# A change to a kernel

A Trainium2 kernel in Tile. Each change is traced through the code before it is run; then its result is given, and at the end why.

## The inputs

From the reference program:

~~~python
D_MODEL = 4096
BATCH = 1
SEQ = 256
DEPTH = 1
HEAD_DIM = 128
DILATED_GROUPS = ((128, 1), (512, 4), (2048, 16))
N_GROUPS = len(DILATED_GROUPS)
HEADS_PER_GROUP = D_MODEL // 512
N_HEADS = HEADS_PER_GROUP * N_GROUPS
QKV_WIDTH = N_HEADS * HEAD_DIM
ATTN_WIDTH = HEADS_PER_GROUP * HEAD_DIM
FOURIER_WIDTH = D_MODEL // 2
FOURIER_GROUPS = 8
FOURIER_GROUP_DIM = FOURIER_WIDTH // FOURIER_GROUPS
N_BRANCHES = 2
ROPE_THETA = 10000.0
NORM_EPS = 1e-6
NEG_INF = -1e30
IN_SPLITS = (QKV_WIDTH, QKV_WIDTH, QKV_WIDTH, ATTN_WIDTH, FOURIER_WIDTH, FOURIER_WIDTH, N_BRANCHES * D_MODEL)
IN_WIDTH = sum(IN_SPLITS)
kernel_name = "hybrid_dilated_attn_fnet_gated_block"
_drawn_inputs = setup_inputs
def setup_inputs(seed: int = 0) -> dict:
    key = jax.random.key(seed)
    ks = jax.random.split(key, 9)
    f32 = jnp.float32
    x = jax.random.normal(ks[0], (BATCH, SEQ, D_MODEL), f32)
    norm_gain = 1.0 + 0.02 * jax.random.normal(ks[1], (DEPTH, D_MODEL), f32)
    w_in = jax.random.normal(ks[2], (DEPTH, D_MODEL, IN_WIDTH), f32) * D_MODEL ** -0.5
    gate_bias = 0.01 * jax.random.normal(ks[3], (DEPTH, N_BRANCHES * D_MODEL), f32)
    w_branch_attn = jax.random.normal(ks[4], (DEPTH, ATTN_WIDTH, D_MODEL), f32) * ATTN_WIDTH ** -0.5
    w_branch_fourier = jax.random.normal(ks[5], (DEPTH, FOURIER_WIDTH, D_MODEL), f32) * FOURIER_WIDTH ** -0.5
    w_out = jax.random.normal(ks[6], (DEPTH, D_MODEL, D_MODEL), f32) * D_MODEL ** -0.5
    final_norm_gain = 1.0 + 0.02 * jax.random.normal(ks[7], (D_MODEL,), f32)
    return {"x": x, "norm_gain": norm_gain, "w_in": w_in, "gate_bias": gate_bias,
            "w_branch_attn": w_branch_attn, "w_branch_fourier": w_branch_fourier,
            "w_out": w_out, "final_norm_gain": final_norm_gain}
def setup_inputs(seed=0):
    import zlib
    import numpy as np
    out = dict(_drawn_inputs(seed))
    spreads = {}
    factors = {'norm_gain': 8.0, 'gate_bias': 41.931, 'final_norm_gain': 7.981}
    for name, (base, spread) in spreads.items():
        noise = np.random.default_rng([zlib.crc32(name.encode()), seed]).standard_normal(out[name].shape)
        drawn = base * np.exp(spread * noise) if base else spread * noise
        out[name] = __import__('jax').numpy.asarray(drawn.astype(out[name].dtype))
    for name, factor in factors.items():
        out[name] = (out[name] * factor).astype(out[name].dtype)
    return out
~~~

## The kernel

This version passes the check below. Parts that the changes do not touch are left out, as marked.

~~~python
from contextlib import ExitStack
import numpy as np
import concourse.bass as bass
import concourse.tile as tile
from concourse import mybir
from concourse._compat import with_exitstack
from concourse.masks import make_identity
F32 = mybir.dt.float32
F32R = mybir.dt.float32r
AF = mybir.ActivationFunctionType
ALU = mybir.AluOpType
AX = mybir.AxisListType
PSUM = bass.MemoryType.PSUM
P = 128
D = 4096
SEQ = 256
NT = SEQ // P
KT = D // P
CW = 512
DH = 128
HPG = 8
NG = 3
HC = CW // DH
KEYS = ((0, 256), (256, 384), (384, 512))
# ... lines 25 to 37 stand in the diff
Q0, K0, V0, ZA0, U0, ZF0, G0 = 0, 3072, 6144, 9216, 10240, 12288, 14336
class InOrder:
    def __init__(self, tc, engine):
        self.tc, self.engine = tc, engine
    def __getattr__(self, name):
        f = getattr(self.engine, name)
# ... lines 44 to 49 stand in the diff
        self.gen, self.urgent, self.after = gen, urgent, list(after)
        self.run(now)
    def run(self, now):
        try:
            self.cost, delay = next(self.gen)
        except StopIteration:
            return False
        self.ready = now + delay
        return True
@with_exitstack
def hybrid_block(ctx: ExitStack, tc: tile.TileContext, x, norm_gain, w_in, gate_bias, w_attn,
                 w_four, w_out, final_gain, rope, mask, dft, out):
    nc = tc.nc
    x = x[0]
    w_in, w_attn, w_four, w_out = w_in[0], w_attn[0], w_four[0], w_out[0]
    pe, dve, act, sp = (InOrder(tc, e) for e in (nc.tensor, nc.vector, nc.scalar, nc.sync))
    def pool(stack, name, bufs=1, **kw):
        return stack.enter_context(tc.tile_pool(name=name, bufs=bufs, **kw))
    const = pool(ctx, "const")
    wpool = pool(ctx, "wpool")
    lhs = pool(ctx, "lhs")
    small = pool(ctx, "small", bufs=4)
    ps_mm = pool(ctx, "ps_mm", space=PSUM)
    ps_s = pool(ctx, "ps_s", bufs=2, space=PSUM)
    ps_t = pool(ctx, "ps_t", bufs=2, space=PSUM)
    dram = pool(ctx, "dram", space=bass.MemoryType.DRAM)
    ident = const.tile([P, P], F32, name="ident")
    make_identity(nc, ident)
    idle = const.tile([P, 1], F32, name="idle")
# ... lines 79 to 84 stand in the diff
        t = Task(task, urgent, clock.now, after)
        if urgent:
            tasks.insert(sum(u.urgent for u in tasks), t)
        else:
# ... lines 89 to 102 stand in the diff
                others += 1
                if others > ABREAST:
                    break
            if any(u in tasks for u in t.after):
                continue
            while t.ready <= clock.now and (t.cost <= clock.credit or clock.credit >= CAP):
                clock.credit -= t.cost
                if not t.run(clock.now):
                    tasks.remove(t)
                    break
    def split(src, hi, lo):
        act.activation(hi, src, AF.Copy)
        dve.tensor_tensor(lo, src, hi.bitcast(F32), op=ALU.subtract)
    def rows(a, t, s):
        return a.rearrange("(m q) d -> q m d", q=2)[t, :, s]
    def blocks(a):
        return a.rearrange("p (b k) -> p b k", k=P)
    def rstd_of(out, ssq):
        for _ in rstd_stages(out, ssq):
            pass
    def rstd_stages(out, ssq):
        n = ssq.shape[1]
        var, std, r, t = (small.tile([P, n], F32, name=f"{v}{n}") for v in ("var", "std", "r", "nt"))
        dve.tensor_scalar(var, ssq, 1.0 / D, EPS, op0=ALU.mult, op1=ALU.add)
        yield 0.0, 1
# ... lines 128 to 130 left out
        if n == 1:
            dve.scalar_tensor_tensor(t, r, var, r, op0=ALU.mult, op1=ALU.mult)
# ... lines 133 to 135 left out
        dve.tensor_scalar(t, t, -0.5, 1.5, op0=ALU.mult, op1=ALU.add)
        dve.tensor_mul(out, r, t)
    def splitting(src, hi, lo):
        yield 0.0, 1
        act.activation(hi, src, AF.Copy)
        yield 0.06 + 0.00104 * src.free_size(), 1
        dve.tensor_tensor(lo, src, hi.bitcast(F32), op=ALU.subtract)
    def flip(dst, src, part=None):
        for i in range(0, P, 32) if part is None else [part * 32]:
            for j in range(0, P, 32):
                dve.transpose(dst[i:i + 32, :, j:j + 32], src[j:j + 32, :, i:i + 32])
    def flipped(dst, src):
        n = src.shape[1]
        for part in range(0, 4, 4 // n):
            yield 16 // n * (0.065 + 0.0345 * n), 0
            for p in range(part, part + 4 // n):
                flip(dst, src, p)
    turns = {}
    spare = []
    def turn(name, shape, dtype):
        n = turns[name] = turns.get(name, -1) + 1
        pools = [wpool] * 3 + (spare if name != "wt" else [])
        return pools[n % len(pools)].tile(shape, dtype, name=f"{name}{n % len(pools)}")
    def gemm(accs, hi, lo, w, c0, lag=0, during=None, loading=None, at=None):
        nk = w.shape[0] // P
        wv = w[:, c0:c0 + CW].rearrange("(k p) n -> p k n", p=P)
        wt = None
        steps = []
        def load(k):
            nonlocal wt
            if k >= nk:
                return
            if k % WG == 0:
                wt = turn("wt", [P, WG, CW], F32)
                n = WG if loading is None or k else WS
                for q in range(0, WG, n):
                    sp.dma_start(wt[:, q:q + n, :], wv[:, k + q:k + q + n, :])
                if loading is not None:
                    loading(k)
            wh = turn("wh", [P, WS, CW], F32R)
            wl = turn("wl", [P, WS, CW], F32R)
            split(wt[:, k % WG:k % WG + WS, :], wh, wl)
            steps.append((wh, wl))
        def multiply(i, j, t):
            if not 0 <= i < len(steps):
                return
            wh, wl = steps[i]
            k = i * WS + j
            a, b = hi[:, k, t * P:(t + 1) * P], lo[:, k, t * P:(t + 1) * P]
            pe.matmul(accs[t], a, wh[:, j, :], start=(k == 0), stop=False)
            pe.matmul(accs[t], a, wl[:, j, :], start=False, stop=False)
            pe.matmul(accs[t], b, wh[:, j, :], start=False, stop=(k == nk - 1))
        load(0)
        if during is not None:
            during(-WS)
        for i in range(nk // WS + lag):
            load((i + 1) * WS)
            if during is not None:
                during(i * WS)
            if at is not None and i == at[0]:
                at[1]()
            step()
            for j in range(WS):
                for t in range(NT):
                    multiply(i - lag * t, j, t)
    users = [[], []]
    def new_accs():
# ... lines 203 to 215 stand in the diff
    nc.gpsimd.dma_start(gr, norm_gain[0].rearrange("(k p) -> k p", p=P))
    XW = WG * P
    NX = D // XW
    xt = [[xp.tile([P, XW], F32, name=f"xt{t}{i}") for i in range(NX)] for t in range(NT)]
    def x_load(i):
        s = slice(i * XW, (i + 1) * XW)
        for t in range(NT):
            sp.dma_start(xt[t][i], rows(x, t, s))
    def x_loads(k):
        for i in {0: (1,), WG: (2,), 2 * WG: range(3, NX)}.get(k, ()):
            x_load(i)
    gc = xp.tile([P, KT], F32, name="gc")
    def gain_transposed():
        gt = ps_s.tile([P, CW], F32, name="sc")
        pe.transpose(gt[:, :KT], gr, ident[:KT, :KT])
        dve.tensor_copy(gc, gt[:, :KT])
    def x_transposed(k):
        pt = ps_t.tile([P, 2, SEQ], F32, name="pt")
        for j in range(2):
            for t in range(NT):
                pe.transpose(pt[:, j, t * P:(t + 1) * P], xt[t][(k + j) // WG][:, (k + j) % WG * P:((k + j) % WG + 1) * P], ident)
        if k == 0:
            gain_transposed()
        for j in range(2):
            g = gc[:, k + j:k + j + 1]
            act.activation(h_hi[:, k + j, :], pt[:, j, :], AF.Copy, scale=g)
            dve.scalar_tensor_tensor(h_lo[:, k + j, :], pt[:, j, :], g, h_hi[:, k + j, :].bitcast(F32),
                                     op0=ALU.mult, op1=ALU.subtract)
    XA = 4
    x_load(0)
    x_transposed(0)
    def x_ahead(k):
        if k + XA < KT:
            x_transposed(k + XA)
    xsq = xp.tile([P, NT, NX], F32, name="xsq")
    rstd_x = const.tile([P, NT], F32, name="rstd_x")
# ... lines 252 to 258 stand in the diff
        yield 1.0, 1
        ssq = small.tile([P, NT], F32, name="xssq")
        dve.reduce_sum(ssq, xsq, axis=AX.X)
        yield from rstd_stages(rstd_x, ssq)
    def silu(dst, ps, r):
        yield 0.0, 0
# ... lines 265 to 300 stand in the diff
        nc.gpsimd.dma_start(mask_t, mask.rearrange("(t p) k -> p t k", p=P))
        def rotated(accs, qT):
            m1s = []
            for t in range(NT):
                v = accs[t].rearrange("p (h d) -> p h d", h=HC)
                m1 = at.tile([P, HC, DH], F32, name="m1")
                m2 = at.tile([P, HC, DH], F32, name="m2")
                yield 1.5, 0
                dve.scalar_tensor_tensor(m1, v, rstd[t], rope_t[:, t, 0:1, :].to_broadcast([P, HC, DH]),
                                         op0=ALU.mult, op1=ALU.mult)
                for lo, hi in ((0, DH // 2), (DH // 2, DH)):
                    dve.scalar_tensor_tensor(m2[:, :, lo:hi], v[:, :, DH - hi:DH - lo], rstd[t],
                                             rope_t[:, t, 1:2, lo:hi].to_broadcast([P, HC, DH // 2]),
                                             op0=ALU.mult, op1=ALU.mult)
                yield 0.6, 0
                dve.tensor_add(m1, m1, m2)
                m1s.append(m1)
            for t in range(NT):
                yield from flipped(qT[:, :, t * P:(t + 1) * P], m1s[t])
        def values(accs, v):
            for t in range(NT):
                yield 0.0, 0
                act.activation(v[:, t, :], accs[t], AF.Copy, scale=rstd[t])
        def attend(half, j, t, qs, ks, vs):
            yield 0.1, 0
            sc = ps_s.tile([P, NS], F32, name="sc")
            for g, (c0, c1) in enumerate(KEYS):
                own = slice(0, SEQ) if g == 0 else slice(t * P, (t + 1) * P)
                pe.matmul(sc[:, c0:c1], qs[g][:, j, t * P:(t + 1) * P], ks[g][:, j, own], start=True, stop=True)
            yield 1.5, LEAD
            sm = at.tile([P, NS], F32, name="sm")
            dve.tensor_tensor(sm, sc, mask_t[:, t, :], op=ALU.add)
            mx = small.tile([P, 1], F32, name="mx")
            dve.reduce_max(mx, sm, axis=AX.X)
            nm = small.tile([P, 1], F32, name="nm")
            dve.tensor_scalar(nm, mx, -SCALE, None, op0=ALU.mult)
            den = small.tile([P, 1], F32, name="den")
            e = at.tile([P, NS], F32, name="pe")
            yield 0.0, 1
            act.activation(e, sm, AF.Exp, bias=nm, scale=SCALE, accum_out=den)
            yield 0.1, 1
            rden = small.tile([P, 1], F32, name="rden")
            dve.reciprocal(rden, den)
            eT = at.tile([P, 4, P], F32, name="pT")
            yield from flipped(eT, blocks(e))
            yield 0.0, 1
            po = ps_t.tile([P, CW], F32, name="pt")
            for b, (g, kt) in enumerate(((0, 0), (0, 1), (1, t), (2, t))):
                pe.matmul(po[:, :DH], eT[:, b, :], vs[g][:, kt, j * DH:(j + 1) * DH], start=(b == 0), stop=(b == 3))
            yield 0.3, LEAD
# ... lines 351 to 358 stand in the diff
                for name, c0, fill, shape in (("q", Q0, rotated, [P, HC, SEQ]), ("k", K0, rotated, [P, HC, SEQ]),
# ... lines 360 to 375 stand in the diff
    a_lo = br.tile([P, HPG, SEQ], F32R, name="a_lo")
# ... lines 377 to 384 stand in the diff
                    s = slice(2 * i, 2 * i + 2)
# ... lines 386 to 492 stand in the diff
        bp = pool(st, "bp", bufs=2)
        def scale_attn(ga, pa):
            for t in range(NT):
                yield 0.75, 0
                dve.tensor_mul(ga[:, t, 0, :], ga[:, t, 0, :], pa[t])
        def merge(c, ga, pf):
            for t in range(NT):
                yield 0.75, 0
                dve.tensor_mul(ga[:, t, 1, :], ga[:, t, 1, :], pf[t])
        def transpose(c, ga):
            for t in range(NT):
                m = bp.tile([P, CW], F32, name="m")
                yield 0.6, 0
                dve.tensor_add(m, ga[:, t, 1, :], ga[:, t, 0, :])
                mT = bp.tile([P, 4, P], F32, name="mT")
                yield from flipped(mT, blocks(m))
                yield from splitting(mT, m_hi[:, 4 * c:4 * c + 4, t * P:(t + 1) * P], m_lo[:, 4 * c:4 * c + 4, t * P:(t + 1) * P])
        before, merging = [], []
        for c in range(8):
            if c > 1:
                finish(before)
            before, ga = merging, bp.tile([P, NT, 2, CW], F32, name="ga")
            for i in range(2):
                nc.gpsimd.dma_start(ga[:, :, i, :], gates_d[:, :, i * D + c * CW:i * D + (c + 1) * CW].rearrange("t p n -> p t n"))
            accs = new_accs()
            gemm(accs, a_hi, a_lo, w_attn, c * CW)
            use(scale_attn(ga, accs))
            accs = new_accs()
            gemm(accs, y_hi, y_lo, w_four, c * CW)
            merging = [spawn(transpose(c, ga), False, use(merge(c, ga, accs)))]
        first = new_accs()
        gemm(first, m_hi, m_lo, w_out, 0, at=(10, lambda: finish(merging)))
    br_stack.close()
    with ExitStack() as st:
        op = pool(st, "op")
        RW = 2 * CW
        res = [[op.tile([P, RW], F32, name=f"res{t}{i}") for i in range(D // RW)] for t in range(NT)]
        parts = op.tile([P, NT, 8], F32, name="fparts")
        fgs = [op.tile([P, CW], F32, name=f"fg{c % 2}") for c in range(8)]
        more = [pool(st, f"spare{i}") for i in range(LAG - 1)]
        def add(c, accs):
            s = slice(c * CW, (c + 1) * CW)
            sp.dma_start(fgs[c], final_gain[None, s].to_broadcast([P, CW]))
            if c % 2 == 0:
                for t in range(NT):
                    sp.dma_start(res[t][c // 2], rows(x, t, slice(c * CW, c * CW + RW)))
            yield 0.0, 0
            for t in range(NT):
# ... lines 541 to 544 left out
                act.activation(junk, rt, AF.Square, accum_out=parts[:, t, c:c + 1])
                yield 0.6, 0
                dve.tensor_mul(rt, rt, fgs[c])
        def last(accs, t):
# ... lines 549 to 552 left out
            act.activation(junk, rt, AF.Square, accum_out=parts[:, t, 7:8])
            yield 1.0, 0
            ssq = small.tile([P, 1], F32, name="ssq")
            dve.reduce_sum(ssq, parts[:, t, :], axis=AX.X)
            r = small.tile([P, 1], F32, name="rstd_o")
            rstd_of(r, ssq)
            for n, (c0, c1) in enumerate(((0, 256), (256, 1024), (1024, 2048), (2048, 3072), (3072, 3584), (3584, 4096))):
                o = res[t][c0 // RW][:, c0 % RW:(c1 - 1) % RW + 1]
                if c0 == 7 * CW:
                    dve.scalar_tensor_tensor(o, o, r, fgs[7], op0=ALU.mult, op1=ALU.mult)
                elif n % 2:
                    act.activation(o, o, AF.Copy, scale=r)
                else:
                    dve.tensor_scalar(o, o, r, None, op0=ALU.mult)
                sp.dma_start(rows(out[0], t, slice(c0, c1)), o)
        use(add(0, first))
        for c in range(1, 7):
            accs = new_accs()
            if c == 6:
                spare.extend(more)
            gemm(accs, m_hi, m_lo, w_out, c * CW)
            use(add(c, accs))
        accs = new_accs()
        sp.dma_start(fgs[7], final_gain[None, 7 * CW:].to_broadcast([P, CW]))
        gemm(accs, m_hi, m_lo, w_out, 7 * CW, LAG, at=(KT // WS, lambda: finish([spawn(last(accs, 0))])))
        finish(list(tasks))
        finish([spawn(last(accs, 1))])
def _constants():
    pos = np.arange(SEQ)
    half = DH // 2
    inv = np.float32(10000.0) ** (-np.arange(half, dtype=np.float32) * np.float32(2.0 / DH))
    ang = (pos.astype(np.float32)[:, None] * inv.astype(np.float32)[None, :]).astype(np.float64)
    cos, sin = np.cos(ang), np.sin(ang)
    rope = np.stack([np.concatenate([cos, cos], 1), np.concatenate([-sin, sin], 1)], 1).astype(np.float32)
    order = np.arange(SEQ).reshape(P, NT).T.reshape(-1)
    d = pos[:, None] - pos[None, :]
# ... lines 589 to 598 stand in the diff
_OUTS = [((1, SEQ, D), "float32")]
def kernel(**inputs):
    import concourse.bacc as _bacc
    from concourse.bass_utils import run_bass_kernel_spmd as _run
    nc = _bacc.Bacc("TRN2", target_bir_lowering=False, num_devices=1)
    arrays, args = {}, []
    given = {name: np.ascontiguousarray(inputs[name]) for name in _INS} | _constants()
    for name, a in given.items():
        arrays[f"in_{name}_dram"] = a
        args.append(nc.dram_tensor(f"in_{name}_dram", a.shape, mybir.dt.from_np(a.dtype), kind="ExternalInput").ap())
    for i, (shape, dtype) in enumerate(_OUTS):
        args.append(nc.dram_tensor(f"out_{i}_dram", shape, mybir.dt.from_np(np.dtype(dtype)), kind="ExternalOutput").ap())
    with tile.TileContext(nc) as tc:
        hybrid_block(tc, *args)
    r = _run(nc, [arrays], core_ids=[0])
    return r.results[0]["out_0_dram"]
~~~

## The check

Each version is built for the chip and then run in the instruction-level simulator with its race detector on. The run must end, and the outputs must be finite and agree with the reference within bounds. A version can fail by a data race, a semaphore race, a deadlock, NaN or inf, wrong values, a read of memory that it has not written, or a refusal by the build. The simulator fills memory that was never written with NaN and refuses most reads of bytes that still belong to an earlier tile. Tile gives a tile its slot at its first write; tiles of one tag take their slots in the order in which the code first writes them, while other ready work may be reordered; a deadlock over slots is found when the kernel is built.

## Change 1, to the kernel above

~~~diff
--- before.py
+++ after.py
@@ -25,13 +25,14 @@
 NS = 512
 EPS = 1e-6
 SCALE = DH ** -0.5
-FW = SEQ // 4 + 1
+FW = P + 1
+UK = 16
 WG = 4
 WS = 2
 LAG = 5
-GA = 4
-GF = (), (8,), (9,), (10, 11, 12)
+GA = (1, 3)
 BUDGET = 1.35
+BUDGET_U = 0.9
 CAP = 1.5
 ABREAST = 2
 LEAD = 3
@@ -44,6 +45,7 @@
         return lambda *a, **k: self.tc.keep_in_program_order(f(*a, **k))
 class Clock:
     now = 0
+    budget = BUDGET
     credit = 0.0
 class Task:
     def __init__(self, gen, urgent, now, after):
@@ -79,6 +81,7 @@
     dve.memset(idle, 0.0)
     act.activation(idle, idle, AF.Copy)
     gates_d = dram.tile([NT, P, 2 * D], F32, name="gates_d")
+    y_d = dram.tile([NT, P, 4 * CW], F32, name="y_d")
     tasks = []
     clock = Clock()
     def spawn(task, urgent=True, after=()):
@@ -89,14 +92,14 @@
             tasks.append(t)
         return t
     def finish(these):
-        while any(t in tasks for t in these):
-            for t in list(these):
-                finish(t.after)
-                if t in tasks and not t.run(clock.now):
+        for t in list(these):
+            finish(t.after)
+            while t in tasks:
+                if not t.run(clock.now):
                     tasks.remove(t)
     def step():
         clock.now += 1
-        clock.credit = min(clock.credit + BUDGET, CAP)
+        clock.credit = min(clock.credit + clock.budget, CAP)
         others = 0
         for t in list(tasks):
             if not t.urgent:
@@ -203,13 +206,12 @@
         n = turns["acc"] = turns.get("acc", -1) + 1
         finish(users[n % 2])
         return [ps_mm.tile([P, CW], F32, name=f"acc{n % 2}{t}") for t in range(NT)]
-    def use(task):
-        users[turns["acc"] % 2] = [spawn(task)]
+    def use(task, after=()):
+        users[turns["acc"] % 2] = [spawn(task, after=after)]
         return users[turns["acc"] % 2]
     h_hi = lhs.tile([P, KT, SEQ], F32R, tag="l_hi", name="h_hi")
     h_lo = lhs.tile([P, KT, SEQ], F32R, tag="l_lo", name="h_lo")
-    szp = ctx.enter_context(tc.tile_pool(name="szp", bufs=1))
-    sz = szp.tile([P, NT, 2 * CW], F32, tag="sz", name="sz")
+    gp = pool(ctx, "gp")
     xs = ctx.enter_context(ExitStack())
     xp = pool(xs, "xp")
     gr = xp.tile([KT, P], F32, name="gr")
@@ -252,7 +254,7 @@
     rstd = [rstd_x[:, t:t + 1] for t in range(NT)]
     def norms():
         for i in range(NX):
-            yield BUDGET, 0
+            yield 0.5, 0
             for t in range(NT):
                 junk = xp.tile([P, XW], F32, name="junk")
                 act.activation(junk, xt[t][i], AF.Square, accum_out=xsq[:, t, i:i + 1])
@@ -265,36 +267,232 @@
         act.activation(dst, ps, AF.Sigmoid, scale=r)
         yield 0.75, 1
         dve.scalar_tensor_tensor(dst, ps, r, dst, op0=ALU.mult, op1=ALU.mult)
+    def gate(c, accs):
+        bias = gp.tile([P, CW], F32, name="bias", bufs=2)
+        nc.gpsimd.dma_start(bias, gate_bias[0:1, c * CW:(c + 1) * CW].to_broadcast([P, CW]))
+        for t in range(NT):
+            sg = gp.tile([P, CW], F32, name="sg", bufs=2)
+            yield 0.75, 0
+            dve.scalar_tensor_tensor(sg, accs[t], rstd[t], bias, op0=ALU.mult, op1=ALU.add)
+            yield 0.0, 1
+            act.activation(sg, sg, AF.Sigmoid)
+            nc.gpsimd.dma_start(gates_d[t, :, c * CW:(c + 1) * CW], sg)
+    gated = [0]
+    def gates(n, after=(), **kw):
+        for _ in range(n):
+            c = gated[0]
+            gated[0] += 1
+            accs = new_accs()
+            gemm(accs, h_hi, h_lo, w_in, G0 + c * CW, **kw)
+            use(gate(c, accs), after)
+    fo = ctx.enter_context(ExitStack())
+    U = {}
+    HK = KT // 2
+    def folding():
+        fp = U["fp"] = pool(fo, "fp")
+        U["ft"] = pool(fo, "ft")
+        spare.append(pool(fo, "spare_u"))
+        dft_t = fp.tile([P, 906], F32, name="dft_t")
+        nc.gpsimd.dma_start(dft_t, dft)
+        U["ct"], U["st"], U["at"] = (dft_t[:, 130 * i:130 * (i + 1)] for i in range(3))
+        U["cc"], U["sc"] = dft_t[:, 390:390 + SEQ], dft_t[:, 390 + SEQ:390 + 2 * SEQ]
+        U["sgn"] = dft_t[:, 902:903]
+        U["hi"] = fp.tile([P, HK, 2, P], F32R, name="f_hi")
+        U["lo"] = fp.tile([P, HK, 2, P], F32R, name="f_lo")
+        U["h128"] = fp.tile([P, KT], F32, name="h128")
+        U["rows"] = fp.tile([P, SEQ], F32, name="rows")
+        U["ea"] = [fp.tile([P, 2, 2, FW], F32, name=f"ea{c}") for c in range(4)]
+        U["od"] = [fp.tile([P, 2, P], F32, name=f"od{c}") for c in range(4)]
+        U["z"] = fp.tile([P, 2, P], F32, name="z")
+        for a in [U["z"], *U["od"]]:
+            nc.gpsimd.memset(a, 0.0)
+        U["norm"] = spawn(norm_rows(), False)
+        U["fold"] = [U["norm"]]
+        for b in range(HK // 4):
+            U["fold"].append(spawn(fold(b), False, U["fold"][-1:]))
+    def norm_rows():
+        ones = U["ft"].tile([P, P], F32, name="ones")
+        nc.gpsimd.memset(ones, 1.0)
+        dg = U["ft"].tile([P, NT, P], F32, name="dg")
+        yield 0.0, 0
+        for t in range(NT):
+            act.activation(dg[:, t, :], ident, AF.Copy, scale=rstd[t])
+        yield 0.0, 1
+        sc = ps_s.tile([P, CW], F32, name="sc")
+        for t in range(NT):
+            pe.matmul(sc[:, t * P:(t + 1) * P], ones, dg[:, t, :], start=True, stop=True)
+        yield 0.0, 1
+        act.activation(U["rows"], sc[:, :SEQ], AF.Copy)
+    def fold(b):
+        s = slice(4 * b, 4 * b + 4)
+        d = slice(4 * b % HK, 4 * b % HK + 4)
+        M = P // 2
+        yield 2.4, 0
+        f = U["ft"].tile([P, 4, SEQ], F32, name="f")
+        dve.tensor_tensor(f, h_hi[:, s, :].bitcast(F32), h_lo[:, s, :].bitcast(F32), op=ALU.add)
+        dve.tensor_tensor(f, f, U["rows"][:, None, :].to_broadcast([P, 4, SEQ]), op=ALU.mult)
+        yield 1.5, 0
+        e = U["ft"].tile([P, 4, 2, P], F32, name="e")
+        for i, op in enumerate((ALU.add, ALU.subtract)):
+            dve.tensor_tensor(e[:, :, i, 1:M], f[:, :, 1:M], f[:, :, P - 1:M:-1], op=op)
+            dve.tensor_tensor(e[:, :, i, M:P], f[:, :, P:P + M], f[:, :, SEQ - 1:P + M - 1:-1], op=op)
+        for i in range(2):
+            act.activation(e[:, :, i, 0:1], f[:, :, 0:1], AF.Copy)
+        act.activation(U["h128"][:, s], f[:, :, M], AF.Copy)
+        yield 0.0, 0
+        act.activation(U["hi"][:, d], e, AF.Copy)
+        yield 1.1, 1
+        dve.tensor_tensor(U["lo"][:, d], e, U["hi"][:, d].bitcast(F32), op=ALU.subtract)
+    usteps = [(half, c, half * HK + 2 * j) for half in range(2) for c in range(4) for j in range(HK // 2)]
+    hooks, raws, parts, uacc, mixing = [0], {}, {}, {}, []
+    def u_load(n):
+        if n < len(usteps):
+            half, c, k = usteps[n]
+            raws[n] = U["fp"].tile([P, 2, CW], F32, name=f"wu{n % 2}")
+            c0 = U0 + c * CW
+            sp.dma_start(raws[n], w_in[k * P:(k + 2) * P, c0:c0 + CW].rearrange("(k p) n -> p k n", p=P))
+    def u_sums(n):
+        half, c, k = usteps[n]
+        finish([U["fold"][1 + k // 4]])
+        w = raws[n].rearrange("p k (g i) -> p k g i", g=2)
+        o = parts[n] = U["fp"].tile([P, 2, 2, P - 1], F32, name="wo")
+        near, far = w[:, :, :, 1:P], w[:, :, :, SEQ - 1:P:-1]
+        for j in range(2):
+            dve.tensor_tensor(o[:, j], near[:, j], far[:, j], op=ALU.subtract)
+            dve.tensor_tensor(near[:, j], near[:, j], far[:, j], op=ALU.add)
+        for j in range(2):
+            e, row, a = w[:, j, :, 0:FW], U["h128"][:, k + j:k + j + 1], U["ea"][c][:, 1]
+            if k + j == 0:
+                dve.tensor_scalar(a, e, row, None, op0=ALU.mult)
+            else:
+                dve.scalar_tensor_tensor(a, e, row, a, op0=ALU.mult, op1=ALU.add)
+    def u_split(n):
+        w, o = raws.pop(n).rearrange("p k (g i) -> p k g i", g=2), parts[n]
+        uh, ul = (turn(v, [P, WS, CW], F32R) for v in ("wh", "wl"))
+        for src, s in ((w[:, :, :, 0:FW], slice(0, 2 * FW)), (o, slice(2 * FW, CW))):
+            for j in range(2):
+                h, l = (a[:, j, s].rearrange("p (g i) -> p g i", g=2) for a in (uh, ul))
+                act.activation(h, src[:, j], AF.Copy)
+                dve.tensor_tensor(l, src[:, j], h.bitcast(F32), op=ALU.subtract)
+        parts[n] = uh, ul
+    def u_multiply(n):
+        half, c, k0 = usteps[n]
+        uh, ul = parts.pop(n)
+        if k0 % HK == 0:
+            uacc[0] = [ps_t.tile([P, CW], F32, name="pt") for _ in range(2)]
+        for j in range(2):
+            k = k0 % HK + j
+            for i, s in enumerate((slice(0, 2 * FW), slice(2 * FW, CW))):
+                a, b = U["hi"][:, k, i, :], U["lo"][:, k, i, :]
+                out_ = uacc[0][i][:, 0:s.stop - s.start]
+                pe.matmul(out_, a, uh[:, j, s], start=(k == 0), stop=False)
+                pe.matmul(out_, a, ul[:, j, s], start=False, stop=False)
+                pe.matmul(out_, b, uh[:, j, s], start=False, stop=(k == HK - 1))
+        if half == 0 and c == 3 and k0 % 4 == 2:
+            U["fold"].append(spawn(fold(HK // 4 + k0 // 4), False, U["fold"][-1:]))
+        if k0 % HK == HK - 2:
+            e = uacc[0][0][:, 0:2 * FW].rearrange("p (g i) -> p g i", g=2)
+            o = uacc[0][1][:, 0:CW - 2 * FW].rearrange("p (g i) -> p g i", g=2)
+            for dst, src in ((U["ea"][c][:, 0], e), (U["od"][c][:, :, 1:P], o)):
+                if half == 0:
+                    act.activation(dst, src, AF.Copy)
+                else:
+                    dve.tensor_tensor(dst, dst, src, op=ALU.add)
+            if half == 1:
+                mixing.append(spawn(mix(c), False, zf_made[c]))
+    def u_hook(k):
+        if k < 0:
+            return
+        h = hooks[0]
+        hooks[0] += 1
+        n, i = h // 3, h % 3
+        if i == 0:
+            if 0 < n <= len(usteps):
+                u_multiply(n - 1)
+            if n < len(usteps):
+                u_sums(n)
+        elif n < len(usteps):
+            if i == 1:
+                u_split(n)
+            else:
+                u_load(n + 2)
+    zfs, zf_made = {}, {}
+    def zf_of(c, accs):
+        zf = zfs[c] = U["ft"].tile([P, NT, CW], F32, name="zf")
+        for t in range(NT):
+            yield from silu(zf[:, t, :], accs[t], rstd[t])
+    def mix(c):
+        M = P // 2
+        for g in range(2):
+            ea, od, z = U["ea"][c], U["od"][c], U["z"]
+            yield 0.0, 1
+            act.activation(z[:, :, 0:1], ea[:, :, g, P:FW], AF.Copy)
+            yield 0.0, 1
+            sc = ps_s.tile([P, CW], F32, name="sc")
+            for o, terms in ((0, ((ea[:, 0, g, 0:P], U["ct"]), (ea[:, 1, g, 0:P], U["at"]))),
+                             (130, ((od[:, g, :], U["st"]), (z[:, 0, :], U["ct"]), (z[:, 1, :], U["at"])))):
+                for i, (a, b) in enumerate(terms):
+                    pe.matmul(sc[:, o:o + 130], a, b, start=(i == 0), stop=(i == len(terms) - 1))
+            yield 0.0, LEAD
+            xs_ = U["ft"].tile([P, 2, NT, P], F32, name="xs_")
+            for i in range(2):
+                r = sc[:, 130 * i:130 * i + FW]
+                act.activation(xs_[:, i, 0, 0:M], r[:, 0:M], AF.Copy)
+                act.activation(xs_[:, i, 1, 0:M], r[:, M + 1:FW], AF.Copy)
+                scale = {"scale": U["sgn"]} if i else {}
+                act.activation(xs_[:, i, 0, M:P], r[:, M:0:-1], AF.Copy, **scale)
+                act.activation(xs_[:, i, 1, M:P], r[:, P:M:-1], AF.Copy, **scale)
+            yield 0.0, 1
+            ys = ps_s.tile([P, CW], F32, name="sc")
+            for t in range(NT):
+                for i, b in enumerate(("cc", "sc")):
+                    pe.matmul(ys[:, t * SEQ:(t + 1) * SEQ], xs_[:, i, t, :], U[b], start=(i == 0), stop=(i == 1))
+            yield 0.7, LEAD
+            y = U["ft"].tile([P, NT, SEQ], F32, name="y")
+            dve.tensor_tensor(y, ys.rearrange("p (t n) -> p t n", t=NT), zfs[c][:, :, g * SEQ:(g + 1) * SEQ], op=ALU.mult)
+            n0 = c * CW + g * SEQ
+            nc.gpsimd.dma_start(y_d[:, :, n0:n0 + SEQ].rearrange("t p n -> p t n"), y)
+    accs = new_accs()
+    gated[0] = 1
+    gemm(accs, h_hi, h_lo, w_in, G0, during=x_ahead, loading=x_loads)
+    normed = spawn(norms())
+    use(gate(0, accs), [normed])
+    def x_done():
+        finish([normed])
+        xs.close()
+        folding()
+    gates(1, at=(8, x_done))
+    u_load(0)
+    u_load(1)
+    clock.budget = BUDGET_U
+    for kind in "ggggggzgzzgz":
+        if kind == "g":
+            gates(1, during=u_hook)
+        else:
+            c = len(zf_made)
+            accs = new_accs()
+            gemm(accs, h_hi, h_lo, w_in, ZF0 + c * CW, during=u_hook)
+            finish(mixing)
+            zf_made[c] = use(zf_of(c, accs))
+    clock.budget = BUDGET
     def silu_za(c, accs):
-        if c == 0:
-            yield from norms()
         for t in range(NT):
             yield from silu(sz[:, t, c * CW:(c + 1) * CW], accs[t], rstd[t])
-    def gates(tiles, chunks):
-        def gate(c, accs):
-            bias, _ = tiles()
-            nc.gpsimd.dma_start(bias, gate_bias[0:1, c * CW:(c + 1) * CW].to_broadcast([P, CW]))
-            for t in range(NT):
-                _, sg = tiles()
-                yield 0.75, 0
-                dve.scalar_tensor_tensor(sg, accs[t], rstd[t], bias, op0=ALU.mult, op1=ALU.add)
-                yield 0.0, 1
-                act.activation(sg, sg, AF.Sigmoid)
-                nc.gpsimd.dma_start(gates_d[t, :, c * CW:(c + 1) * CW], sg)
-        for c in chunks:
-            accs = new_accs()
-            gemm(accs, h_hi, h_lo, w_in, G0 + c * CW)
-            use(gate(c, accs))
+    def mixed():
+        finish(mixing)
+        spare.clear()
+        fo.close()
     for c in range(2):
         accs = new_accs()
-        gemm(accs, h_hi, h_lo, w_in, ZA0 + c * CW, **(dict(during=x_ahead, loading=x_loads) if c == 0 else {}))
+        gemm(accs, h_hi, h_lo, w_in, ZA0 + c * CW, **(dict(during=lambda k: u_hook(k) if k == 0 else None, at=(14, mixed)) if c == 0 else {}))
+        if c == 0:
+            szp = pool(ctx, "szp")
+            sz = szp.tile([P, NT, 2 * CW], F32, name="sz")
         use(silu_za(c, accs))
-    xs.close()
     with ExitStack() as st:
-        gp = pool(st, "gp", bufs=2)
         ap = pool(st, "ap")
         at = pool(st, "at", bufs=2)
-        qp = pool(st, "qp", bufs=9)
+        qp = pool(st, "qp", bufs=12)
         rope_t = ap.tile([P, NT, 2, DH], F32, name="rope_t")
         nc.gpsimd.dma_start(rope_t, rope.rearrange("(t p) s d -> p t s d", p=P))
         mask_t = ap.tile([P, NT, NS], F32, name="mask_t")
@@ -351,8 +549,7 @@
             h = half * HC + j
             oz = sz[:, t, h * DH:(h + 1) * DH]
             dve.scalar_tensor_tensor(oz, po[:, :DH], rden, oz, op0=ALU.mult, op1=ALU.mult)
-        def gate_tiles():
-            return gp.tile([P, CW], F32, name="bias"), gp.tile([P, CW], F32, name="sg")
+        heads = []
         for half in range(2):
             got, made = {}, []
             for g in range(NG):
@@ -360,16 +557,14 @@
                                               ("v", V0, values, [P, NT, CW])):
                     accs = new_accs()
                     gemm(accs, h_hi, h_lo, w_in, c0 + g * 1024 + half * CW)
+                    if len(got) == 3:
+                        finish(heads)
                     got[name, g] = qp.tile(shape, F32, tag="qkv", name=name)
                     made += use(fill(accs, got[name, g]))
             heads = [spawn(attend(half, j, t, *([got[n, g] for g in range(NG)] for n in "qkv")), False, made)
                      for j in range(HC) for t in range(NT)]
-            gates(gate_tiles, range(GA * half, GA * half + GA))
-            if half == 1:
-                zf_first = new_accs()
-                gemm(zf_first, h_hi, h_lo, w_in, ZF0)
-                finish(list(tasks))
-            finish(heads)
+            gates(GA[half])
+        finish(heads)
     br_stack = ctx.enter_context(ExitStack())
     br = pool(br_stack, "br")
     a_hi = br.tile([P, HPG, SEQ], F32R, name="a_hi")
@@ -377,8 +572,7 @@
     y_hi = br.tile([P, 16, SEQ], F32R, name="y_hi")
     y_lo = br.tile([P, 16, SEQ], F32R, name="y_lo")
     with ExitStack() as st:
-        fp = pool(st, "fp")
-        ft = pool(st, "ft", bufs=2)
+        ft = pool(st, "ft2", bufs=2)
         def attn_transposed():
             for t in range(NT):
                 for i in range(4):
@@ -386,107 +580,25 @@
                     aT = ft.tile([P, 2, P], F32, name="yT")
                     yield from flipped(aT, blocks(sz[:, t])[:, s, :])
                     yield from splitting(aT, a_hi[:, s, t * P:(t + 1) * P], a_lo[:, s, t * P:(t + 1) * P])
-        flat = spawn(attn_transposed(), False)
-        dft_t = fp.tile([P, NT, 2 * FW], F32, name="dft_t")
-        nc.gpsimd.dma_start(dft_t, dft.rearrange("t p k -> p t k"))
-        H = SEQ // 4
-        def zf_of(accs, zf):
-            for t in range(NT):
-                yield from silu(zf[:, t, :], accs[t], rstd[t])
-        def u_of(accs, u):
-            for t in range(NT):
-                yield 0.0, 0
-                act.activation(u[:, t].rearrange("p (g q) i -> p g q i", q=2),
-                               accs[t].rearrange("p (g i q) -> p g q i", g=2, q=2), AF.Copy, scale=rstd[t])
-        def over_tokens(u, ab, d, ps):
-            yield 0.0, 1
-            pt = ps.tile([P, CW], F32, name="pt" if ps is ps_t else "sc")
-            for t in range(NT):
-                pe.matmul(pt[:, 2 * FW * t:2 * FW * (t + 1)], u[:, t, d, :], dft_t[:, t, :], start=True, stop=True)
-            yield 0.0, LEAD
-            eo = ft.tile([P, 2, 2, FW], F32, name="eo")
-            act.activation(eo.rearrange("p t s k -> p (t s k)"), pt[:, :4 * FW], AF.Copy)
-            def part(t, s, back):
-                k = eo[:, t, s, H:0:-1] if back else eo[:, t, s, 0:H]
-                return k.rearrange("p (m q) -> p m q", q=2)
-            def place(s, i):
-                o = ab[:, d, s, :].rearrange("p (q m) -> p m q", q=2)
-                return o[:, i * H // 2:(i + 1) * H // 2, :]
-            yield 1.1, 1
-            for s in range(2):
-                dve.tensor_add(place(s, 0), part(0, s, False), part(1, s, False))
-                dve.tensor_sub(place(s, 2), part(0, s, False), part(1, s, False))
-                dve.tensor_sub(place(s, 1), part(s, s, True), part(1 - s, s, True))
-            dve.tensor_add(place(0, 3), part(0, 0, True), part(1, 0, True))
-            dve.scalar_tensor_tensor(place(1, 3), part(0, 1, True), -1.0, part(1, 1, True),
-                                     op0=ALU.mult, op1=ALU.subtract)
-        def over_channels(zf, ab, c, gi, t, ps):
-            yield 0.0, 1
-            pt = ps.tile([P, CW], F32, name="pt" if ps is ps_t else "sc")
-            for q in range(2):
-                for s in range(2):
-                    k = (q * 2 + s) * FW
-                    pe.matmul(pt[:, k:k + FW], ab[:, gi * 2 + q, s, t * P:(t + 1) * P],
-                              dft_t[:, q, s * FW:(s + 1) * FW], start=True, stop=True)
-            yield 0.0, LEAD
-            eo = ft.tile([P, 2, 2, FW], F32, name="eo")
-            act.activation(eo.rearrange("p t s k -> p (t s k)"), pt[:, :4 * FW], AF.Copy)
-            yield 1.3, 1
-            lo = ft.tile([P, 2, FW], F32, name="lo")
-            dve.tensor_add(lo, eo[:, 0], eo[:, 1])
-            hi = ft.tile([P, 2, FW], F32, name="hi")
-            dve.tensor_sub(hi, eo[:, 0], eo[:, 1])
-            y = ft.tile([P, SEQ], F32, name="y")
-            dve.tensor_sub(y[:, 0:H], lo[:, 0, 0:H], lo[:, 1, 0:H])
-            dve.tensor_add(y[:, 2 * H - 1:H - 1:-1], hi[:, 0, 1:FW], hi[:, 1, 1:FW])
-            dve.tensor_sub(y[:, 2 * H:3 * H], hi[:, 0, 0:H], hi[:, 1, 0:H])
-            dve.tensor_add(y[:, 4 * H - 1:3 * H - 1:-1], lo[:, 0, 1:FW], lo[:, 1, 1:FW])
-            dve.tensor_mul(y, y, zf[:, t, gi * SEQ:(gi + 1) * SEQ])
-            yT = ft.tile([P, 2, P], F32, name="yT")
-            yield from flipped(yT, blocks(y))
-            b = c * 4 + gi * 2
-            yield from splitting(yT, y_hi[:, b:b + 2, t * P:(t + 1) * P], y_lo[:, b:b + 2, t * P:(t + 1) * P])
-        def abreast(a, b):
-            live = [[g, *next(g)] for g in (a, b)]
-            while live:
-                for l in list(live):
-                    yield l[1], l[2] if l is live[0] else 0
-                    try:
-                        l[1:] = next(l[0])
-                    except StopIteration:
-                        live.remove(l)
-        sums = {}
-        def tokens_in(u, c):
-            ab = sums[c] = ft.tile([P, 4, 2, SEQ], F32, name="ab", bufs=1)
-            for d in (0, 2):
-                yield from abreast(over_tokens(u, ab, d, ps_t), over_tokens(u, ab, d + 1, ps_s))
-        def channels_of(c, zf):
-            for gi in range(2):
-                yield from abreast(over_channels(zf, sums[c], c, gi, 0, ps_t), over_channels(zf, sums[c], c, gi, 1, ps_s))
-        first, second, older, count = [], [], [], [0]
-        def late_tiles():
-            count[0] += 1
-            return z2[:, count[0] % 2], z2[:, 2 + count[0] % 3]
-        for c in range(4):
-            accs = zf_first if c == 0 else new_accs()
-            if c > 0:
-                gemm(accs, h_hi, h_lo, w_in, ZF0 + c * CW)
-            finish(older)
-            zf = ft.tile([P, NT, CW], F32, name="zf")
-            ready = use(zf_of(accs, zf))
-            accs = new_accs()
-            gemm(accs, h_hi, h_lo, w_in, U0 + c * CW)
-            finish(first)
-            u = ft.tile([P, NT, 4, P], F32, name="u", bufs=1)
-            older, last_use = second, use(u_of(accs, u))
-            first = [spawn(tokens_in(u, c), False, ready + last_use + second)]
-            second = [spawn(channels_of(c, zf), False, first)]
-            if c == 1:
-                finish([flat])
-                z2 = szp.tile([P, 8, CW], F32, tag="sz", name="z2")
-            gates(late_tiles, GF[c])
-        finish(second)
-    gates(late_tiles, range(13, 16))
+        def y_transposed():
+            for c in range(4):
+                yb = ft.tile([P, NT, CW], F32, name="yb")
+                nc.gpsimd.dma_start(yb, y_d[:, :, c * CW:(c + 1) * CW].rearrange("t p n -> p t n"))
+                for i in range(2):
+                    yield 0.0, 4 if i == 0 else 1
+                    pt = ps_t.tile([P, 2, SEQ], F32, name="pt")
+                    for j in range(2):
+                        for t in range(NT):
+                            b = (2 * i + j) * P
+                            pe.transpose(pt[:, j, t * P:(t + 1) * P], yb[:, t, b:b + P], ident)
+                    k = 4 * c + 2 * i
+                    yield 0.0, LEAD
+                    act.activation(y_hi[:, k:k + 2, :], pt, AF.Copy)
+                    yield 0.7, 1
+                    dve.tensor_tensor(y_lo[:, k:k + 2, :], pt, y_hi[:, k:k + 2, :].bitcast(F32), op=ALU.subtract)
+        flat = [spawn(attn_transposed(), False), spawn(y_transposed(), False)]
+        gates(2)
+        finish(flat)
     m_hi = lhs.tile([P, KT, SEQ], F32R, tag="l_hi", name="m_hi")
     m_lo = lhs.tile([P, KT, SEQ], F32R, tag="l_lo", name="m_lo")
     with ExitStack() as st:
@@ -589,10 +701,18 @@
     masks = [np.where(ok, 0.0, -1e30)[order][:, order] for ok in (np.abs(d) <= 64, d % 4 == 0, d % 16 == 0)]
     own = [np.concatenate([m[:P, :P], m[P:, P:]], 0) for m in masks[1:]]
     mask = np.concatenate([masks[0]] + own, 1).astype(np.float32)
-    a = 2 * np.pi * ((order[:, None] * np.arange(FW)[None, :]) % SEQ) / SEQ
-    dft = np.concatenate([np.cos(a), np.sin(a)], 1) / 16.0
+    half = SEQ // 2
+    s_in = np.concatenate([np.arange(0, half, 2), np.arange(1, half, 2)])
+    s_out = np.concatenate([np.arange(0, half + 1, 2), np.arange(1, half, 2), [0]])
+    a = 2 * np.pi * ((s_in[:, None] * s_out[None, :]) % SEQ) / SEQ
+    b = 2 * np.pi * ((np.arange(half)[:, None] * pos[None, :]) % SEQ) / SEQ
+    turned = -np.sin(b)
+    turned[0] = (-1.0) ** pos
+    alternate = np.broadcast_to((-1.0) ** s_out, a.shape)
+    dft = np.concatenate([np.cos(a), np.sin(a), alternate, np.cos(b), turned], 1) / 16.0
     dft[np.abs(dft) < 1e-12] = 0.0
-    dft = dft.astype(np.float32).reshape(NT, P, 2 * FW)
+    sign = np.where(np.arange(half) == 0, 1.0, -1.0)
+    dft = np.concatenate([dft, np.repeat(sign[:, None], 4, 1)], 1).astype(np.float32)
     rope = rope[order]
     return {"c_rope": rope, "c_mask": mask, "c_dft": dft}
 _INS = ["x", "norm_gain", "w_in", "gate_bias", "w_branch_attn", "w_branch_fourier", "w_out", "final_norm_gain"]
~~~

### Trace

1. The diff, hunk by hunk.
- Constants: `FW` becomes 129, `GA = (1, 3)`, and `BUDGET_U` is new.
- `Clock` gains a budget. DRAM tile `y_d` is [2,128,2048]. `finish` now drains one task at a time.
- `use` takes `after`. `szp` moves later and `gp` becomes a long-lived pool.
- `norms` costs 0.5 a stage. New stacks and tasks: `fo` (`fp`, `ft`, `spare_u`), `norm_rows`, `fold`, `u_*`, `mix`, and the order `"ggggggzgzzgz"`.
- Attention: `qp` grows from 9 to 12 slots, and `heads` finish later.
- Fourier block: replaced by `y_transposed`. The constants `c_dft` become [128,906].

2. Is every gate block made once? Block 0 is direct and block 1 comes from `gates(1, at=(8, x_done))`. The string holds eight `g`: blocks 2 to 9. `GA` gives 10 to 13, and the last `gates(2)` gives 14 and 15. All sixteen are covered.

3. Does `gate(0)` read `rstd` before it exists? `use(gate(0, accs), [normed])` stops at the first yield, after the bias DMA. `step` skips a task whose `after` is live, and `finish` drains `after` first. `x_done` finishes `normed` before `xs.close()`. The transposes end at `k + XA` = 30, in the first gemm. That closes.

4. Hook count. Each gemm gives 16 hooks with k >= 0, so 12 gemms give 192 = 3 * 64. Hook 192 in the ZA gemm is `u_hook(k) if k == 0`, which runs `u_multiply(63)`. First trip: hook 0 `u_sums(0)`, hook 1 `u_split(0)`, hook 2 `u_load(2)`, hook 3 `u_multiply(0)`. Tile `wu0` is reloaded only after its split, and `wo` is rewritten only after its split.

5. Fold indices. `U["fold"]` holds norm and folds 0 to 3, and k = 14 asks for index 4. In half 0, c = 3, k0 = 2, 6, 10, 14 append folds 4 to 7 at indices 5 to 8. Step 32 asks for index 5, appended by then. Fold 4 overwrites chunks 0 to 3 after `u_multiply` for k0 = 2, their last half-0 reader.

6. Is `zf_made[c]` there when `mix(c)` is spawned? The multiplies of n = 39, 47, 55, 63 come at hooks 120, 144, 168, 192, in gemms 7, 9, 10 and the ZA gemm. The `z` gemms are 6, 8, 9, 11. All four entries exist. `zf` has one slot, and `finish(mixing)` precedes each new `zf_of`: mix 0 ends before zf 1, and so on.

7. Token folding. Token 2m+t sits at t*128+m. Even tokens: `f[:, :, 1:M]` pairs m with 128-m (127 down to 65), 63 elements. Odd tokens pair m with 127-m (255 down to 192), 64 elements. `s_in` has this order. Token 128 is column 64, kept in `h128`. The odd part's element 0 holds token 0, but row 0 of `st` is sin 0 = 0.

8. Channel folding. `near` 1 to 127 pairs with `far` 255 to 129. Even columns are 2*129 = 258 and odd columns 254, together 512. `ea[:, 1]` keeps per-partition products for token 128. The matmul with the alternating table sums the partitions and applies (-1)^s. It is first written at `k + j == 0`.

9. `mix`. `od` column 0 stays zero from the memset, and `z` column 0 carries channel 128. `turned[0] = (-1.0) ** pos` is its cosine. Rows of `r`: 65 even outputs, 64 odd, one pad. Mirrors `M:0:-1` and `P:M:-1` are 64 elements each, and `sgn` is +1 for row 0 and -1 otherwise. Table offsets are 130, 260, 390, 646, 902, total 906. Scales 1/16 * 1/16 match 256 by 256. The values agree with the cos cos minus sin sin form.

10. PSUM. `uacc` takes both `pt` slots for eight steps. No other user of `ps_t` is emitted until attention. The two accumulators are separate banks. In `sc` and `ys` each group ends before the next `start`. The Trainium skill's PSUM page says a `first_mm` clears the bank's bits, not its data, so finished columns survive.

11. Slots `wh`/`wl`. The modulus goes from 3 to 4 in gemm 1 at i = 8. Turns 24 and 25 are live in slots 0 and 1. The next turns are 26 in slot 2, 27 in slot 3 and 28 in slot 0 after step 8 is done. A `u_split` tile, turn b, is read before turn b+4 is made. That closes.

12. Going back to three. Turns before the ZA gemm: 14*16 + 64 = 288. Step s uses turn 288+s. At i = 14, `load(30)` has made turn 303, and 303 % 4 = 3, so step 15's operands lie in `spare_u`. Then `mixed` runs `fo.close()`, and `multiply(15, ...)` reads them afterwards. Are the bytes given away before that read? `szp` opens after this `gemm` returns, so every new tile there is first written later in the program than these matmuls. A release depends on all accessors of its tile, and releases are generated after tracing, so the later tile waits for these reads. Whether closing a pool also bars later use of its tiles is not visible in the printed lines. This is an open risk, not a found fault.

13. Space at the fold stage, bytes per partition. const 576, `wpool` 24576 + 24576, `lhs` 65536, `small` 15*4*32 = 1920, `gp` 8192: 125376. `fp`: 3648 + 32768 + 128 + 1024 + 8320 + 4096 + 1024 + 8192 + 2048 = 61248. `ft`: 512 + 1024 + 3*4096 + 2*2048 = 17920. `spare_u` 8192. Total 212736 against about 212,800: under 100 spare.

14. Later stages. Attention: 125376 + 8192 + 2048 + 4096 + 20480 + 49152 = 209344, which fits. Merge: 133568 + 49152 + 24576 = 207296. The output stage is about 203264 before any left-out tile.

15. `qkv` slots. Half 0 holds nine and half 1 takes three more. At `len(got) == 3`, `finish(heads)` comes before the thirteenth tile. At most two heads are in flight, and `at` has two slots, so the sequential `finish` takes no third slot.

16. `y_d`. Four `mix` tasks, two groups each, write columns `c * CW + g * SEQ`: all 2048. The dependency on the DRAM tile orders the reads in `y_transposed`. Each `pt` is exactly one 2 KiB bank. Both are in `flat`, finished before `y_hi` is used.

17. Operand legality. GpSimd touches only SBUF and DRAM. No VectorE instruction has two PSUM inputs. The F32R widths 258 and 254 fit a bank, and F32 pairs with F32 in `mix`.

18. Weighing. No fault is certain. The riskiest access is the read of turn 303 after `fo.close()`, covered by the release depending on all accessors and by `szp` opening after the gemm. Next is the thin space margin. The forecast is a pass, with a build refusal or a stale-tile read as the alternatives.

Verdict before the run: it passes the check (chance of passing: 66 in 100).

### Result

The version passed the check. It also gave the right result on a Trainium2 chip.

## Why change 1 passed

A near version deadlocked:

~~~text
DeadlockException: Deadlock detected!
Tile bias_10307 (needed by I-10308, InstDMACopy from kernel.py::272) is waiting for a slot of tag 'bias' (without tag= or offset=, a tile's tag is its name) of pool 'gp' (bufs=1); all of that tag's slots are held by bias_6102.
Tile zf_5625 (needed by I-5648, InstActivation from kernel.py::45) is waiting for a slot of tag 'zf' (without tag= or offset=, a tile's tag is its name) of pool 'ft' (bufs=1); all of that tag's slots are held by zf_5128.
[cut]
~~~

From that version to this one (the hunks that bear on the fault; 8 others are left out):

~~~diff
--- before.py
+++ after.py
@@ -269,5 +269,5 @@
         dve.scalar_tensor_tensor(dst, ps, r, dst, op0=ALU.mult, op1=ALU.mult)
     def gate(c, accs):
-        bias = gp.tile([P, CW], F32, name="bias")
+        bias = gp.tile([P, CW], F32, name="bias", bufs=2)
         nc.gpsimd.dma_start(bias, gate_bias[0:1, c * CW:(c + 1) * CW].to_broadcast([P, CW]))
         for t in range(NT):
@@ -471,4 +473,5 @@
             accs = new_accs()
             gemm(accs, h_hi, h_lo, w_in, ZF0 + c * CW, during=u_hook)
+            finish(mixing)
             zf_made[c] = use(zf_of(c, accs))
     clock.budget = BUDGET
~~~

The change gives `zf` one slot in `ft`, and `mix` reads it in both groups. `mix(1)` is spawned at hook 144, the first of the gemm for the second of the adjacent `z` entries. Its delays per group are 1, 1, 3, 1 and 3, so the last read of `zfs[1]` comes no earlier than 18 steps on, while that gemm makes 16.

Without a drain, `zf_of(2)` writes its tile first. The `finish(mixing)` before `zf_made[c] = use(zf_of(c, accs))` emits the pending reads first.

The near version lacked that line. Its message says `zf_5625` waits for the slot held by `zf_5128`, and I-5648 is an activation, which fits `silu`'s first write. The ids likely name `zf` 2 and `zf` 1; the message does not say so.

`bias_10307` waiting on `bias_6102` is likely downstream: by its id, `bias_6102` belongs to a gate after the `zf` stall. `bufs=2` matches the two-deep `users`; no run shown has the drain with `bufs=1`, so whether the second slot was needed is open.

The rule comes from the section on the check and the message: a slot goes at first write, in code order, so where `keep_in_program_order` holds the engines to the order written, as here, an older tile's reader placed behind a newer tile's blocked write closes a cycle. The earlier kernel's `ft` had `bufs=2` and `finish(older)`.

The trace in hindsight. The forecast was right. Step 6 decided it: it names the single `zf` slot and the drain that orders each `mix` before the next `zf`. It did not count the 18 steps against 16 that make the drain necessary. Step 18 ranked other risks higher. The trace never tested the `bias` slots or the chained folds that share single `f` and `e` slots.

Step 9 is loose: the 65 even and 64 odd outputs are columns of `r`, not rows, and the pad is the 130th column of the table, outside the 129 that `r` takes. The recounts agree, among them hooks 120, 144, 168 and 192, turn 303 in slot 3, and 212736 bytes against about 212,800.

Step 12 left open whether a tile may be read after `fo.close()`; the pass settles that the build and simulator allow it here. The thin margin of step 13 also held. Steps 14 and 18 leaned partly on left-out lines or open builder behaviour.

To carry over. When a change keeps a tile in a one-slot tag and leaves its reader to a deferred task, count the reader's minimum delay in steps against the steps before the next tile's first write, and look for a drain before that write. When a message lists several waiting tiles, compare their ids before taking the first as the cause.
